# A change to a kernel

A Trainium2 kernel in Tile for eight cores. Each change is traced through the code before it is run; then its result is given, and at the end why.

## The inputs

From the reference program:

~~~python
D_MODEL = 1024
BATCH = 1
SEQ = 1024
DEPTH = 1
CHUNK = 64
RNN_WIDTH = 1024
RNN_HEADS = 8
RNN_HEAD_DIM = RNN_WIDTH // RNN_HEADS
CONV_WIDTH = 4
LRU_C = 8.0
SGU_WIDTH = 1024
SGU_GROUPS = 8
SGU_GROUP_DIM = SGU_WIDTH // SGU_GROUPS
SGU_BLOCK = 2 * CHUNK
D_FF = 3 * D_MODEL
FFN_CONV_WIDTH = 3
N_BRANCHES = 2
N_MOD = 6
EPS = 1e-6
IN_COLS = 2 * RNN_WIDTH + 2 * SGU_WIDTH + N_BRANCHES * D_MODEL
kernel_name = "hybrid_rglru_sgu_convffn_block"
_drawn_inputs = setup_float32
def setup_float32(seed: int = 0) -> dict:
    key = jax.random.key(0)
    ks = jax.random.split(key, 26)
    def nrm(k, shape, scale):
        return jax.random.normal(k, shape, jnp.float32) * scale
    a_c = jax.random.uniform(ks[12], (DEPTH, RNN_WIDTH), jnp.float32, 0.9, 0.999)
    s = a_c ** (1.0 / LRU_C)
    lru_lambda = jnp.log(s) - jnp.log1p(-s)
    return {
        "x": nrm(ks[0], (BATCH, SEQ, D_MODEL), 1.0),
        "c": nrm(ks[1], (BATCH, D_MODEL), 1.0),
        "w_ada": nrm(ks[2], (DEPTH, D_MODEL, N_MOD * D_MODEL), D_MODEL ** -0.5),
        "b_ada": nrm(ks[3], (DEPTH, N_MOD * D_MODEL), 0.02),
        "norm_mix_g": 1.0 + nrm(ks[4], (DEPTH, D_MODEL), 0.05),
        "w_in": nrm(ks[5], (DEPTH, D_MODEL, IN_COLS), D_MODEL ** -0.5),
        "rnn_conv_w": nrm(ks[6], (DEPTH, CONV_WIDTH, RNN_WIDTH), CONV_WIDTH ** -0.5),
        "rnn_conv_b": nrm(ks[7], (DEPTH, RNN_WIDTH), 0.02),
        "lru_w_a": nrm(ks[8], (DEPTH, RNN_HEADS, RNN_HEAD_DIM, RNN_HEAD_DIM), RNN_HEAD_DIM ** -0.5),
        "lru_b_a": nrm(ks[9], (DEPTH, RNN_WIDTH), 0.02),
        "lru_w_x": nrm(ks[10], (DEPTH, RNN_HEADS, RNN_HEAD_DIM, RNN_HEAD_DIM), RNN_HEAD_DIM ** -0.5),
        "lru_b_x": nrm(ks[11], (DEPTH, RNN_WIDTH), 0.02),
        "lru_lambda": lru_lambda,
        "sgu_ln_g": 1.0 + nrm(ks[13], (DEPTH, SGU_WIDTH), 0.05),
        "sgu_ln_b": nrm(ks[14], (DEPTH, SGU_WIDTH), 0.02),
        "sgu_w_s": nrm(ks[15], (DEPTH, SGU_GROUPS, SGU_BLOCK, SGU_BLOCK), SGU_BLOCK ** -0.5),
        "sgu_b_s": 1.0 + nrm(ks[16], (DEPTH, SGU_GROUPS, SGU_BLOCK), 0.1),
        "w_branch_a": nrm(ks[17], (DEPTH, RNN_WIDTH, D_MODEL), RNN_WIDTH ** -0.5),
        "w_branch_b": nrm(ks[18], (DEPTH, SGU_WIDTH, D_MODEL), SGU_WIDTH ** -0.5),
        "w_out": nrm(ks[19], (DEPTH, D_MODEL, D_MODEL), D_MODEL ** -0.5),
        "norm_ffn_g": 1.0 + nrm(ks[20], (DEPTH, D_MODEL), 0.05),
        "w_up": nrm(ks[21], (DEPTH, D_MODEL, 2 * D_FF), D_MODEL ** -0.5),
        "ffn_conv_w": nrm(ks[22], (DEPTH, FFN_CONV_WIDTH, 2 * D_FF), FFN_CONV_WIDTH ** -0.5),
        "ffn_conv_b": nrm(ks[23], (DEPTH, 2 * D_FF), 0.02),
        "w_down": nrm(ks[24], (DEPTH, D_FF, D_MODEL), D_FF ** -0.5),
        "norm_final_g": 1.0 + nrm(ks[25], (D_MODEL,), 0.05),
    }
def setup_float32(seed=0):
    import zlib
    import numpy as np
    out = dict(_drawn_inputs(seed))
    spreads = {}
    factors = {'lru_b_a': 38.301,
     'lru_b_x': 8.0,
     'sgu_ln_g': 6.996,
     'sgu_ln_b': 28.588,
     'ffn_conv_b': 6.072,
     'rnn_conv_b': 3.577,
     'sgu_b_s': 3.564,
     'norm_ffn_g': 2.725}
    for name, (base, spread) in spreads.items():
        noise = np.random.default_rng([zlib.crc32(name.encode()), seed]).standard_normal(out[name].shape)
        drawn = base * np.exp(spread * noise) if base else spread * noise
        out[name] = __import__('jax').numpy.asarray(drawn.astype(out[name].dtype))
    for name, factor in factors.items():
        out[name] = (out[name] * factor).astype(out[name].dtype)
    return out
def setup_inputs():
    return {k: jnp.asarray(v).astype(jnp.bfloat16) for k, v in setup_float32(0).items()}
~~~

## The kernel

This version passes the check below. Parts that the changes do not touch are left out, as marked.

~~~python
from concourse import mybir, bass, masks
from concourse.libnrt import PhysicalAddress, get_dma_mask_from_physical, logical_to_physical_core_id
BF = mybir.dt.bfloat16
F32 = mybir.dt.float32
AF = mybir.ActivationFunctionType
OP = mybir.AluOpType
SH = ("core_a", "core_b", "hbm")
EPS = 1e-6
def input_shard_spec():
    return {
        "rnn_conv_w": (None, None, SH),
        "rnn_conv_b": (None, SH),
        "lru_w_a": (None, SH, None, None),
        "lru_b_a": (None, SH),
        "lru_w_x": (None, SH, None, None),
        "lru_b_x": (None, SH),
        "lru_lambda": (None, SH),
        "sgu_ln_g": (None, SH),
        "sgu_ln_b": (None, SH),
        "sgu_w_s": (None, SH, None, None),
        "sgu_b_s": (None, SH, None),
    }
def kernel(tc, ins, outs):
    nc = tc.nc
    V, S, G, T = nc.vector, nc.scalar, nc.gpsimd, nc.tensor
    out = outs[0]
    def bc(ap, shape):
        return ap.to_broadcast(shape)
    def dep(later, earlier, reason):
        tc.add_manual_dep(
            later.ins, earlier.ins.name,
            mybir.DependencyInfo(mybir.DependencyClass.Sync, mybir.DependencyReason.DATA), reason=reason)
    with tc.sbuf_pool(name="sb", bufs=1) as pool, tc.psum_pool(name="ps", bufs=1) as pp, \
            tc.manual_schedule():
        def tl(shape, dt=BF, name=None, tag=None, bufs=None):
            kw = {}
            if tag is not None:
                kw["tag"] = tag
            if bufs is not None:
                kw["bufs"] = bufs
            return pool.tile(shape, dt, name=name, **kw)
        cnt = [0]
        def ps(tag="mm", shape=(128, 512), bufs=None, dt=F32):
            bufs = {"mm": 5, "bb": 2, "sm": 1}[tag]
            cnt[0] += 1
            return pp.tile(list(shape), dt, name=f"p{cnt[0]}_{tag}", tag=tag, bufs=bufs)
        e0r = tl([128, 8, 2], F32, "e0r")
        e1r = tl([128, 8, 4], F32, "e1r")
        str_ = [tl([128, 8, 24], F32, f"str{w}") for w in range(2)]
        yar = [tl([128, 8, 64], BF, f"yar{w}") for w in range(2)]
        ubr = [tl([128, 8, 64], BF, f"ubr{w}") for w in range(2)]
        tgr = [tl([128, 8, 2, 64], BF, f"tgr{w}") for w in range(2)]
        H2 = [tl([128, 8, 8, 64], BF, f"H2{w}") for w in range(2)]
        acr = [[tl([128, 8, 64], BF, f"acr{w}{j}") for j in range(3)] for w in range(2)]
        shared = [e0r, e1r, *str_, *yar, *ubr, *tgr, *H2, *acr[0], *acr[1]]
        with tc.collective(replica_groups=[list(range(8))], shared_outs=[s[:] for s in shared], sems=27) as cc:
            si = [0]
            groups = {}
            def xch(dst, src, a2a, grp=None, n=1):
                st = groups.setdefault(grp, [None, 0, []]) if grp else [None, 0, []]
                if st[0] is None:
                    st[0] = cc.sems[si[0]]
                    si[0] += 1
                if a2a:
                    pat = dict(rearrange="R p S f -> S p R f")
                else:
                    pat = dict(repeat="R p f -> S p R f")
                st[1] += cc.remote_dma_broadcast_einops(dst, src, remote_sem=st[0], **pat)
                st[2].append(dst)
                if len(st[2]) == n:
                    cc.wait_inc(st[0], st[1], acquire=st[2])
                return cc.last_trigger
            inflight = []
            def load(dst, src, nbytes, lim=1100000):
                d_ = nc.sync.dma_start(out=dst, in_=src)
                tot = nbytes
                for e, nb in reversed(inflight):
                    tot += nb
                    if tot > lim:
                        dep(d_, e, "bounded load depth")
                        break
                inflight.append((d_, nbytes))
                return d_
            X = ins["x"][0]
            wada = ins["w_ada"][0].rearrange("(k p) c -> p k c", p=128)
# ... lines 86 to 102 left out
            S.dma_start(out=rowsL[8:9, :], in_=ins["lru_lambda"][:, :])
            pid = nc.sync.partition_id()
            for w in range(2):
                load(xo[w * 64:(w + 1) * 64, :], xo_src[w, bass.ds(pid * 64, 64), :], 131072)
            ada1 = tl([128, 8, 256], BF, "ada1", tag="ada", bufs=2)
            for hh in range(2):
                load(ada1[:, 4 * hh:4 * hh + 4, :], wada[:, 4 * hh:4 * hh + 4, bass.ds(pid * 256, 256)], 262144,
                     lim=2000000)
            nc.sync.dma_start(out=rowsE[0:8, :], in_=ins["norm_mix_g"][0].rearrange("(a p) -> a p", p=128))
            nc.sync.dma_start(out=rowsE[8:10, :], in_=bada[bass.ds(pid * 2, 2), :])
            w_sec = {}
            winT = tl([128, 6144], BF, "winT", tag="win")
            def load_sec(nm, base, width):
                o = {"xr": 0, "zv": 1024, "gr": 2048, "zu": 3072, "g": 4096}[nm]
                w_sec[nm] = winT[:, o:o + 8 * width].rearrange("p (k c) -> p k c", k=8)
                return [load(w_sec[nm][:, 4 * h:4 * h + 4, :], win[:, 4 * h:4 * h + 4, bass.ds(pid * width + base, width)],
                             256000) for h in range(2)]
            load_sec("xr", 0, 128)
            first_w = load_sec("zv", 3072, 128)[0]
            nc.sync.dma_start(out=lwa[:], in_=ins["lru_w_a"][0, 0])
            nc.sync.dma_start(out=lwx[:], in_=ins["lru_w_x"][0, 0])
            nc.sync.dma_start(out=ws[:], in_=ins["sgu_w_s"][0, 0])
            gr_w = load_sec("gr", 1024, 128)[1]
            load_sec("g", 4096, 256)
            second_w = load_sec("zu", 2048, 128)[0]
            nc.sync.dma_start(out=rowsC[0:8, :], in_=ins["norm_ffn_g"][0].rearrange("(a p) -> a p", p=128))
            nc.sync.dma_start(out=rowsC[8:16, :], in_=ins["norm_final_g"][:].rearrange("(a p) -> a p", p=128))
            nc.sync.dma_start(out=rowsC[16:20, :], in_=bada[bass.ds(pid * 4 + 16, 4), :])
            nc.sync.dma_start(out=fcr[0:3], in_=fcw[:, :, bass.ds(pid * 384, 384)])
            nc.sync.dma_start(out=fcr[3:4], in_=fcb[:, :, bass.ds(pid * 384, 384)])
            def load_big(src, nm, tag):
                wt = tl([128, 8, 1024], BF, nm, tag=tag)
                s = src.rearrange("(k p) c -> p k c", p=128)
                for i in range(8):
                    load(wt[:, i, :], s[:, i, :], 262144)
                return wt
            wB = load_big(ins["w_branch_b"][0], "wB", "wb")
            wA = load_big(ins["w_branch_a"][0], "wA", "wa")
# ... lines 141 to 149 left out
            wu = tl([128, 8, 2, 384], BF, "wu")
            for kk in range(4):
                for s_ in range(2):
                    load(wu[:, 2 * kk:2 * kk + 2, s_, :], wup[:, 2 * kk:2 * kk + 2, s_, bass.ds(pid * 384, 384)],
                         200000)
            ones = tl([128, 512], BF, "ones")
            V.memset(ones[:], 1.0)
            identf = tl([128, 128], F32, "identf")
            masks.make_identity(nc, identf[:])
# ... lines 159 to 163 left out
            V.memset(mhalf[:], -0.5)
            epst = tl([128, 1], F32, "epst")
            V.memset(epst[:], EPS)
            dmy = tl([128, 2], F32, "dmy")
            V.memset(dmy[:], 0.5)
            for i, nm in enumerate(["rnn_conv_b", "lru_b_a", "lru_b_x"]):
                G.dma_start(out=rowsA[4 + i:5 + i, :], in_=ins[nm][:, :])
            G.dma_start(out=rowsA[0:4, :], in_=ins["rnn_conv_w"][0])
            def warm(n):
                p = ps("mm")
                for _ in range(n):
                    T.matmul(p[:], ones[:, 0:128], ones[:], start=True, stop=True)
            S.activation(dmy[:, 1:2], dmy[:, 0:1], AF.Gelu_apprx_tanh)
            warm(4)
            pL = ps("sm", bufs=2, dt=BF, shape=(128, 32))
            T.transpose(pL[:, 0:9], rowsL[:], ident[0:9, 0:9])
            colL = tl([128, 9], F32, "colL")
# ... lines 181 to 190 left out
            def own_rstd(w):
                b = slice(64 * w, 64 * w + 64)
                V.scalar_tensor_tensor(sqj[b, 0:512], xo[b, 0:512], 1.0 / 1024, xo[b, 0:512], OP.mult, OP.mult,
                                       accum_out=ssq[b, 0:1])
                S.activation(sqj[b, 512:1024], xo[b, 512:1024], AF.Square, scale=1.0 / 32, accum_out=ssq[b, 1:2])
                V.scalar_tensor_tensor(ssq[b, 0:1], ssq[b, 0:1], EPS, ssq[b, 1:2], OP.add, OP.add)
                G.tensor_tensor(ssq[b, 0:1], ssq[b, 0:1], mhalf[b, 0:1], OP.pow)
            def own_dg(w):
                b = slice(64 * w, 64 * w + 64)
                V.tensor_scalar(dg[b, :], ident[b, 64 * w:64 * w + 64], ssq[b, 0:1], None, OP.mult)
            own_rstd(0)
            own_dg(0)
            def ada_mm(wt, psum, n, col0):
                for q in range(n):
                    for k in range(8):
                        T.matmul(psum[:, col0 + q:col0 + q + 1], wt[:, k, q * 128:(q + 1) * 128], cact[:, k:k + 1],
                                 start=(k == 0), stop=(k == 7))
            e0s = tl([128, 2], F32, "e0s")
            xn = [tl([128, 8, 64], BF, f"xn{w}", tag="xn", bufs=2) for w in range(2)]
            def own_t(w):
                pn = [ps(t, shape=(128, 128 * n)) for t, n in (("bb", 1), ("mm", 1), ("mm", 2))]
                for k in range(8):
                    i = min(k // 2, 2)
                    T.matmul(pn[i][:, (k - 2 * i) * 64:(k - 2 * i + 1) * 64],
                             xo[64 * w:64 * w + 64, k * 128:(k + 1) * 128],
                             dg[64 * w:64 * w + 64, :], start=True, stop=True)
                return pn
            def own_ev(w, pn):
                r = [p_[:].rearrange("p (a b) -> p a b", b=64) for p_ in pn]
                S.activation(xn[w][:, 0:2, :], r[0], AF.Copy)
                if w == 1:
                    S.activation(xn[w][:, 2:4, :], r[1], AF.Copy)
                else:
                    V.tensor_copy(xn[w][:, 2:4, :], r[1])
                return S.activation(xn[w][:, 4:8, :], r[2], AF.Copy)
            def own_send(w, parts, after=None):
                for i_, (k0, k1) in enumerate(parts):
                    t_ = xch(H2[w][:, :, k0:k1, :].rearrange("p r k t -> p r (k t)"),
                             xn[w][:, k0:k1, :].rearrange("p k t -> p (k t)"), False,
                             *(("n1", 2) if w else ()))
                    if i_ == 0 and after is not None:
                        dep(t_, after, "loads first")
            own_ev(0, own_t(0))
            own_send(0, ((0, 2),))
            pm1 = ps("sm", bufs=2, shape=(128, 8))
            pA = ps("mm", dt=BF, shape=(128, 32))
# ... lines 237 to 243 left out
            pX = ps("bb", dt=BF, shape=(128, 1024), bufs=2)
# ... lines 245 to 260 left out
            hTs = {}
            def modulate(w, k, eng):
                h_ = tl([128, 512], BF, f"hT{w}{k}", tag=f"hT{k}", bufs=2)
                src = H2[w][:, :, k, :]
                dst = h_[:].rearrange("p (r t) -> p r t", t=64)
                if eng is S:
                    S.activation(dst, src, AF.Identity, bias=B1[:, k:k + 1], scale=A1[:, k:k + 1])
                else:
                    eng.tensor_scalar(dst, src, A1[:, k:k + 1], B1[:, k:k + 1], OP.mult, OP.add)
                hTs.setdefault(w, {})[k] = h_
            def sec_mm(w, nm, c0=0):
                p = ps("mm")
                for k in range(8):
                    T.matmul(p[:], w_sec[nm][:, k, c0:c0 + 128], hTs[w][k][:], start=(k == 0), stop=(k == 7))
                return p
# ... lines 276 to 278 left out
            def rnn_halo():
                V.tensor_scalar(hh[:], hx[:], cw[0], None, OP.mult)
                V.scalar_tensor_tensor(hh[:, 0:2], hx[:, 1:3], cw[1], hh[:, 0:2], OP.mult, OP.add)
                V.scalar_tensor_tensor(hh[:, 0:1], hx[:, 2:3], cw[2], hh[:, 0:1], OP.mult, OP.add)
            def rnn_mm(w):
                p = sec_mm(w, "xr")
                c1 = tl([128, 512], BF, f"c1{w}", tag="c1")
                S.activation(c1[:], p[:], AF.Identity, bias=cb, scale=cw[3])
                st8[w]["px"], st8[w]["c1"] = p, c1
            def rnn_cv(w):
                p, c1 = st8[w]["px"], st8[w]["c1"]
                xc = tl([128, 512], BF, f"xc{w}", tag="xc")
                if w == 1:
                    V.tensor_tensor(c1[:, 0:3], c1[:, 0:3], hh[:], OP.add)
                V.scalar_tensor_tensor(c1[:, 1:512], p[:, 0:511], cw[2], c1[:, 1:512], OP.mult, OP.add)
                V.scalar_tensor_tensor(c1[:, 2:512], p[:, 0:510], cw[1], c1[:, 2:512], OP.mult, OP.add)
                V.scalar_tensor_tensor(xc[:, 3:512], p[:, 0:509], cw[0], c1[:, 3:512], OP.mult, OP.add)
                V.tensor_copy(xc[:, 0:3], c1[:, 0:3])
                if w == 0:
                    V.tensor_copy(hx[:], p[:, 509:512])
                st8[w]["xc"] = xc
            def zv_mm(w):
                p = ps("mm")
                hT = hTs[w]
                for kh in range(2):
                    for t in range(4):
                        for k in range(4 * kh, 4 * kh + 4):
                            T.matmul(p[:, t * 128:(t + 1) * 128], hT[k][:, t * 128:(t + 1) * 128],
                                     w_sec["zv"][:, k, :], start=(t == 0 and k == 0), stop=(k == 7),
                                     skip_group_check=True)
                v = tl([128, 4, 128], BF, f"v{w}", tag="v", bufs=2)
                S.activation(v[:].rearrange("p a b -> p (a b)"), p[:], AF.Gelu_apprx_tanh)
                st8[w]["v"] = v
            def zv_stats(w):
                v = st8[w]["v"]
                st = tl([128, 24], F32, f"st{w}", tag="st", bufs=2)
                for t in range(4):
                    V.bn_stats(st[:, t * 6:(t + 1) * 6], v[:, t, :])
                xch(str_[w][:], st[:], False)
# ... lines 318 to 320 left out
                pr = ps("mm")
                T.matmul(pr[:], lwa[:], xc[:], start=True, stop=True)
                pi = ps("mm")
# ... lines 324 to 332 left out
            def rnn_exp(w):
                tr = st8[w]["tr"]
                S.activation(tr[:], tr[:], AF.Exp, bias=sp4[:], scale=sp4[:])
            def rnn_act(w):
                d = st8[w]
                tr, t_ = d["tr"], d["t_"]
                S.activation(t_[:], t_[:], AF.Sqrt, scale=0.25)
            def rnn_c1(w):
                d = st8[w]
                V.scalar_tensor_tensor(d["t_"][:], d["tr"][:], 1.0, d["t_"][:], OP.add, OP.mult)
                V.tensor_tensor(d["t_"][:], d["t_"][:], d["ti"][:], OP.mult)
            def rnn_c2(w):
                d = st8[w]
                h = tl([128, 512], F32, f"h{w}", tag="h")
                init = 0.0 if w == 0 else hcar[:]
                V.tensor_tensor_scan(h[:], d["tr"][:], d["t_"][:], init, OP.mult, OP.add)
                d["h"] = h
            def rnn_c3(w):
                d = st8[w]
                h = d["h"]
                yg = tl([128, 8, 64], BF, f"yg{w}", tag="yg", bufs=1)
                (G, V)[w].tensor_tensor(yg[:].rearrange("p a b -> p (a b)"), h[:], d["gr"][:], OP.mult)
                xch(yar[w][:], yg[:], True, f"b{w}", 3 - w)
                if w == 0:
                    V.tensor_copy(hcar[:], h[:, 511:512])
            def sec(w, nm, c0=0, key=None):
                st8[w]["p" + (key or nm)] = sec_mm(w, nm, c0)
            def gelu_of(w, nm):
                g = tl([128, 512], BF, f"{nm}_{w}", tag=f"gl{nm}", bufs=2)
                S.activation(g[:], st8[w]["p" + nm][:], AF.Gelu_apprx_tanh)
                st8[w][nm] = g
            def gate_mm(w, b):
                sec(w, "g", b * 128, f"g{b}")
            def gate_act(w, b):
                if b == 0:
                    st8[w]["tg"] = tl([128, 8, 2, 64], BF, f"tg{w}", tag="tg", bufs=1)
                tg = st8[w]["tg"]
                p = st8[w][f"pg{b}"]
                S.activation(tg[:, :, b, :], p[:].rearrange("p (s f) -> p s f", f=64), AF.Tanh, scale=0.5)
                if b == 1:
                    xch(tgr[w][:].rearrange("p s b f -> p s (b f)"), tg[:].rearrange("p s b f -> p s (b f)"), True,
                        f"b{w}", 3 - w)
            def sgu_norm1(w):
                mv = tl([128, 4, 2], F32, f"mv{w}", tag="mv")
                rs = tl([128, 4], F32, f"rs{w}", tag="rs")
                for t in range(4):
                    V.bn_aggr(mv[:, t, :], str_[w][:, :, t * 6:(t + 1) * 6])
                V.tensor_scalar(rs[:], mv[:, :, 1], EPS, None, OP.add)
                G.tensor_tensor(rs[:], rs[:], mhalf[:], OP.pow)
                st8[w]["mv"], st8[w]["rs"] = mv, rs
            def sgu_norm2(w):
                v, mv, rs = st8[w]["v"], st8[w]["mv"], st8[w]["rs"]
                for t in range(4):
                    G.tensor_scalar(v[:, t, :], v[:, t, :], mv[:, t, 0:1], rs[:, t:t + 1], OP.subtract, OP.mult)
            def mix_mm(w):
                v = st8[w]["v"]
                p = ps("mm")
                for t in range(4):
                    T.matmul(p[:, t * 128:(t + 1) * 128], v[:, t, :], wsT[:], start=True, stop=True)
                st8[w]["pmix"] = p
            def mix_ev(w):
                p = st8[w]["pmix"]
                sg = tl([128, 512], BF, f"sg{w}", tag="sg")
                V.scalar_tensor_tensor(sg[:].rearrange("p (a b) -> p a b", b=128),
                                       p[:].rearrange("p (a b) -> p a b", b=128), lng,
                                       bc(Cb[:, None, :], [128, 4, 128]), OP.mult, OP.add)
                ub = tl([128, 8, 64], BF, f"ub{w}", tag="ub", bufs=1)
                V.tensor_tensor(ub[:].rearrange("p a b -> p (a b)"), sg[:], st8[w]["zu"][:], OP.mult)
                xch(ubr[w][:], ub[:], True, *((f"b{w}", 3) if w == 0 else ()))
            for k, e_ in enumerate((V, V, V, G, V, V, V, V)):
                modulate(0, k, e_)
            own_dg(1)
            for i, nm in enumerate(["sgu_ln_g", "sgu_ln_b"]):
                G.dma_start(out=rowsB[i:1 + i, :], in_=ins[nm][:, :])
            G.dma_start(out=bsr[:], in_=ins["sgu_b_s"][0])
# ... lines 408 to 411 left out
            V.tensor_scalar(sp4[:], sp[:], -4.0, None, OP.mult)
            pP = ps("sm", dt=BF, shape=(128, 16))
            T.transpose(pP[:, 0:7], rowsA[:], ident[0:7, 0:7])
            colA = tl([128, 10], F32, "colA")
# ... lines 416 to 433 left out
            rnn_exp(0)
            pW = ps("sm", dt=BF, shape=(128, 136))
            T.transpose(pW[:, 0:128], ws[:], ident[:])
            T.transpose(pW[:, 128:130], rowsB[:], ident[0:2, 0:2])
# ... lines 438 to 440 left out
            gate_mm(0, 0)
            pC = ps("sm", bufs=2, shape=(128, 256))
            T.matmul(pC[:, 0:128], ones[:, 0:128], wsT[:], start=True, stop=True)
            T.matmul(pC[:, 128:256], ones[0:1, 0:128], bsr[:], start=True, stop=True)
            Cb = tl([128, 128], F32, "Cb")
            V.tensor_copy(Cb[:], pC[:, 128:256])
            V.scalar_tensor_tensor(Cb[:], pC[:, 0:128], lnb, Cb[:], OP.mult, OP.add)
            for k, e_ in enumerate((G, G, G, G, V, V, V, V)):
                modulate(1, k, e_)
            gate_act(0, 0)
# ... lines 451 to 453 left out
            sgu_norm2(0)
            rnn_act(0)
            rnn_c1(0)
            sec(0, "zu")
            pD = ps("sm", bufs=2, dt=BF, shape=(128, 64))
            T.transpose(pD[:, 0:20], rowsC[:], ident[0:20, 0:20])
            for i in range(6):
                T.transpose(pD[:, 20 + 4 * i:24 + 4 * i], fcr[:, i // 3, (i % 3) * 128:(i % 3 + 1) * 128],
                            ident[0:4, 0:4])
            colC = tl([128, 44], F32, "colC")
            V.tensor_copy(colC[:], pD[:, 0:44])
            gelu_of(0, "zu")
            rnn_mm(1)
            mix_mm(0)
            rnn_c2(0)
            rnn_c3(0)
            mix_ev(0)
            rnn_cv(1)
            zv_mm(1)
            zv_stats(1)
            sec(1, "gr")
            gelu_of(1, "gr")
            rnn_b(1)
            rnn_exp(1)
            rnn_act(1)
            sec(1, "zu")
            gelu_of(1, "zu")
            x2 = [tl([128, 8, 64], F32, f"x2{w}") for w in range(2)]
            r64 = lambda a: a.rearrange("p (a b) -> p a b", b=64)
            f3 = lambda a: a.rearrange("p a b c -> p (a b) c")
            def ws_half(p, wt, rhs, h, ms=range(4)):
                for m in ms:
                    for k in range(8):
                        T.matmul(p[:, m * 64:(m + 1) * 64], wt[:, k, (4 * h + m) * 128:(4 * h + m + 1) * 128],
                                 rhs[:, k, :], start=(k == 0), stop=(k == 7))
            mp = {}
            hs = (slice(0, 4), slice(4, 8))
            def branch_mm(w, b, halves=(0, 1), ms=range(4)):
                for h in halves:
                    if ms[0] == 0:
                        p = ps(("bb", "mm")[h], shape=(128, 256))
                        mp[(w, b, h)] = r64(p[:])
                        mp[(w, b, h, "p")] = p
                    ws_half(mp[(w, b, h, "p")], (wA, wB)[b], (yar, ubr)[b][w], h, ms)
            mpart = {}
            def m_mul(w, b, i, last=False):
                if i == 0:
                    mpart[(w, b)] = tl([128, 8, 64], F32, f"m{b}{w}", tag="F", bufs=3)
                    if last:
                        mp[w] = tl([128, 8, 64], BF, f"mm{w}", tag="m", bufs=2)
                tg = f3(tgr[w][:, 4 * b:4 * b + 4])
                V.scalar_tensor_tensor(mpart[(w, b)][:, hs[i], :], tg[:, hs[i], :], 1.0, mp[(w, b, i)], OP.add, OP.mult)
            def m_add(w, b, i):
                V.tensor_tensor(mp[w][:, hs[i], :], mpart[(w, b)][:, hs[i], :], mpart[(w, 1 - b)][:, hs[i], :], OP.add)
            def merge(w, b, last):
                for i in range(2):
                    m_mul(w, b, i, last)
                    if last:
                        m_add(w, b, i)
            def outproj(w):
                po = [ps(t, shape=(128, 256)) for t in ("bb", "mm")]
                for ph in ((0, 0), (0, 1), (1, 0), (1, 1)):
                    kh, mh = ph
                    for m in range(4):
                        for k in range(4 * kh, 4 * kh + 4):
                            T.matmul(po[mh][:, m * 64:(m + 1) * 64],
                                     wO[:, k, (4 * mh + m) * 128:(4 * mh + m + 1) * 128], mp[w][:, k, :],
                                     start=(m == 0 and k == 0), stop=(k == 7), skip_group_check=True)
                mp[(w, "o")] = po
            def addres(dst, po, gate, res, sq, nm):
                for i, h in enumerate(hs):
                    t1 = tl([128, 4, 64], F32, f"{nm}{i}", tag="H", bufs=2)
                    V.tensor_tensor(t1[:], r64(po[i][:]), bc(gate[:, h, None], [128, 4, 64]), OP.mult)
                    V.tensor_tensor(dst[:, h, :], t1[:], res[:, h, :], OP.add)
                    S.activation(sq[:, h, :], dst[:, h, :], AF.Square)
            def resid(w):
                sq = tl([128, 8, 64], BF, f"sq{w}", tag="sq", bufs=2)
                addres(x2[w], mp[(w, "o")], hg1, xoT[:, :, w, :], sq, f"bt{w}")
                mp[(w, "sq")] = sq
            def ymul(w):
                y = tl([128, 8, 64], F32, f"y{w}", tag="F", bufs=3)
                V.tensor_tensor(y[:], x2[w][:], bc(A2[:, :, None], [128, 8, 64]), OP.mult)
                mp[(w, "y")] = y
            def ssum(w):
                p = ps("sm", bufs=2, shape=(128, 64))
                for k in range(8):
                    T.matmul(p[:], ones[:, 0:128], mp[(w, "sq")][:, k, :], start=(k == 0), stop=(k == 7))
                rb = tl([128, 64], F32, f"rb{w}", tag="rb", bufs=2)
                S.activation(rb[:], p[:], AF.Sqrt, bias=epst[:], scale=1.0 / 1024)
                V.reciprocal(rb[:], rb[:])
                mp[(w, "rb")] = rb
                mp[(w, "h2")] = tl([128, 8, 64], BF, f"h2{w}", tag="h2", bufs=1)
            def h2_mul(w, h):
                y = mp[(w, "y")]
                V.tensor_tensor(y[:, h, :], y[:, h, :], bc(mp[(w, "rb")][:, None, :], [128, 4, 64]), OP.mult)
            def h2_add(w, h):
                h2 = mp[(w, "h2")]
                for k in range(h.start, h.stop):
                    op = S.activation(h2[:, k, :], mp[(w, "y")][:, k, :], AF.Identity, bias=B2[:, k:k + 1])
                xch(H2[w][:, :, h, :].rearrange("p r k t -> p r (k t)"),
                    h2[:, h, :].rearrange("p k t -> p (k t)"), False, *(("h1", 2) if w else ()))
                return op
            def h2_(w):
                for h in hs:
                    h2_mul(w, h)
                    h2_add(w, h)
# ... lines 560 to 564 left out
            B2 = tl([128, 8], F32, "B2")
            g2 = tl([128, 8], F32, "g2")
            r4 = lambda a: a.rearrange("p (a b) -> p a b", b=4)
            branch_mm(0, 0)
            merge(0, 1, False)
            merge(0, 0, True)
            pm2 = ps("sm", bufs=2, shape=(128, 8))
            for hh in range(2):
                ada_mm(ada2[hh], pm2, 2, 2 * hh)
            e1s = tl([128, 4], F32, "e1s")
            V.scalar_tensor_tensor(e1s[:], pm2[:, 0:4], 0.5, colC[:, 16:20], OP.mult, OP.add)
            xch(e1r[:], e1s[:], False)
            gate_mm(1, 0)
            gate_act(1, 0)
# ... lines 579 to 584 left out
            gate_act(1, 1)
            S.activation(dmy[:, 1:2], dmy[:, 0:1], AF.Sqrt)
            V.tensor_scalar(r4(hg1[:]), e1r[:, 0:2, :], 0.5, None, OP.mult)
            V.tensor_copy(r4(B2[:]), e1r[:, 2:4, :])
            V.scalar_tensor_tensor(r4(A2[:]), e1r[:, 4:6, :], 1.0, r4(colC[:, 0:8]), OP.add, OP.mult)
            V.tensor_copy(r4(g2[:]), e1r[:, 6:8, :])
            outproj(0)
            resid(0)
# ... lines 593 to 599 left out
            branch_mm(1, 0)
            h2_mul(0, hs[0])
            h2_add(0, hs[0])
            h2_mul(0, hs[1])
            h2_op = h2_add(0, hs[1])
            m_mul(1, 0, 0, True)
            m_add(1, 0, 0)
            m_mul(1, 0, 1)
            m_add(1, 0, 1)
            outproj(1)
            resid(1)
            wD = [None] * 3
            def load_down(j, tag):
                wt = tl([128, 8, 1024], BF, f"wD{j}", tag=tag)
                s = ins["w_down"][0].rearrange("(r j p) c -> j p r c", j=3, p=128)
                for i in range(8):
                    d_ = load(wt[:, i, :], s[j, :, i, :], 262144)
                    if i == j == 0:
                        dep(d_, h2_op, "exchange first")
                wD[j] = wt
            load_down(0, "wa")
            load_down(1, "wb")
            load_down(2, "wo")
            halo = [None] * 6
            zbs, cvs = {}, {}
            cc4 = lambda i, t: colC[:, 20 + 4 * i + t:21 + 4 * i + t]
            def up_mm(w, j, s_):
                i = s_ * 3 + j
                n = 6 * w + 2 * j + s_
                p = ps("mm")
                for k in range(8):
                    T.matmul(p[:], wu[:, k, s_, j * 128:(j + 1) * 128], H2[w][:, :, k, :],
                             start=(k == 0), stop=(k == 7))
                a = tl([128, 512], BF, f"fa{w}{i}", tag=["c1", "xc", "ti", "fa"][n % 4])
                S.activation(a[:], p[:], AF.Identity, bias=cc4(i, 3), scale=cc4(i, 2))
                zbs[(w, i)] = (p, a)
            def up_cv(w, j, s_):
                i = s_ * 3 + j
                p, a = zbs[(w, i)]
                if w == 1:
                    V.scalar_tensor_tensor(a[:, 0:1], halo[i][:, 1:2], cc4(i, 1), a[:, 0:1], OP.mult, OP.add)
                    V.scalar_tensor_tensor(a[:, 0:2], halo[i][:], cc4(i, 0), a[:, 0:2], OP.mult, OP.add)
                V.scalar_tensor_tensor(a[:, 1:512], p[:, 0:511], cc4(i, 1), a[:, 1:512], OP.mult, OP.add)
                V.scalar_tensor_tensor(a[:, 2:512], p[:, 0:510], cc4(i, 0), a[:, 2:512], OP.mult, OP.add)
                if w == 0:
                    halo[i] = tl([128, 2], F32, f"halo{i}")
                    V.tensor_copy(halo[i][:], p[:, 510:512])
                cvs[(w, i)] = a
            def up_gelu(w, j):
                g = tl([128, 512], BF, f"fg{w}{j}", tag=["sg", "fg"][(3 * w + j) % 2])
                S.activation(g[:], cvs[(w, j)][:], AF.Gelu_apprx_tanh)
                cvs[(w, j, "g")] = g
            def up_mul(w, j):
                ac = tl([128, 8, 64], BF, f"ac{w}{j}", tag="ac", bufs=3)
                V.tensor_tensor(ac[:].rearrange("p a b -> p (a b)"), cvs[(w, j, "g")][:], cvs[(w, 3 + j)][:], OP.mult)
                xch(acr[w][j][:], ac[:], True)
            def phaseC(w, j):
                up_mm(w, j, 0)
                up_cv(w, j, 0)
                up_mm(w, j, 1)
                up_gelu(w, j)
                up_cv(w, j, 1)
                up_mul(w, j)
            def down(p, w, j):
                nm = 8 // len(p)
                for m in range(8):
                    for k in range(8):
                        T.matmul(p[m // nm][:, (m % nm) * 64:(m % nm + 1) * 64],
                                 wD[j][:, k, m * 128:(m + 1) * 128], acr[w][j][:, k, :],
                                 start=(j == 0 and m % nm == 0 and k == 0), stop=(j == 2 and k == 7),
                                 skip_group_check=True)
            late = []
            xz = [tl([128, 8, 64, 2], BF, f"xz{w}") for w in range(2)]
            f2 = lambda a: a.rearrange("p a b -> p (a b)")
            def final_a(w, p):
                sq = tl([128, 8, 64, 2], BF, f"fsq{w}", tag="fsq", bufs=1)
                n, nm = len(p), 8 // len(p)
                for i in range(n):
                    h = slice(nm * i, nm * i + nm)
                    hf = (nm * i) // 4
                    x3 = xz[w][:, h, :, hf]
                    if w == 1 and i == n - 1:
                        for m in range(nm):
                            V.scalar_tensor_tensor(xz[w][:, nm * i + m, :, hf], p[i][:, m * 64:(m + 1) * 64],
                                                   g2[:, nm * i + m:nm * i + m + 1], x2[w][:, nm * i + m, :],
                                                   OP.mult, OP.add)
                        S.activation(sq[:, h, :, 0], x3, AF.Square)
                        V.tensor_tensor(sq[:, h, :, 1], x3, x3, OP.mult)
                    else:
                        t1 = tl([128, nm, 64], F32, f"ft{w}{i}", tag="H", bufs=2)
                        V.tensor_tensor(t1[:], r64(p[i][:]), bc(g2[:, h, None], [128, nm, 64]), OP.mult)
                        V.tensor_tensor(x3, t1[:], x2[w][:, h, :], OP.add)
                        for d in range(2):
                            S.activation(sq[:, h, :, d], x3, AF.Square)
                return sq
            def final_b(w, sq):
                pt = [ps("mm", shape=(128, 256)) for _ in range(2)]
                p2 = ps("sm", bufs=2, shape=(128, 8))
                for ks in (range(6), range(6, 8)):
                    for k in ks:
                        hf, kk = k // 4, k % 4
                        T.matmul(pt[kk // 2][:, (kk % 2) * 128:(kk % 2 + 1) * 128], f2(xz[w][:, k]),
                                 dgF[:, k, :], start=(kk % 2 == 0 and hf == 0), stop=(hf == 1),
                                 skip_group_check=True)
                    for k in ks:
                        T.matmul(p2[:, 0:1], f2(sq[:, k]), ones[:, 0:1], start=(k == 0), stop=(k == 7))
                rv = tl([128, 1], F32, f"frv{w}", tag="frv", bufs=2)
                S.activation(rv[:], p2[:, 0:1], AF.Sqrt, bias=epst[:], scale=1.0 / 1024)
                V.reciprocal(rv[:], rv[:])
                o = tl([128, 512], BF, f"o{w}", tag="o", bufs=1)
                S.activation(o[:, 0:256], pt[0][:], AF.Copy, scale=rv[:])
                V.tensor_scalar(o[:, 256:512], pt[1][:], rv[:], None, OP.mult)
                fr = H2[w][:].rearrange("p r k t -> p r (k t)")
                grps = (((1, 8),),) if w == 0 else (((4, 5),), ((5, 6), (1, 2)), ((2, 3),), ((6, 7), (3, 4)), ((7, 8),))
                sems = cc.sems[si[0]:si[0] + len(grps)]
                si[0] += len(grps)
                for arm in tc.SwitchCoreId([mybir.EngineType.Pool], n=256):
                    rank = arm.logical % 8
                    phys = [logical_to_physical_core_id(arm.logical - rank + r, arm.node_id_4, trn_type="TRN2")
                            for r in range(8)]
                    mask = [get_dma_mask_from_physical(p_, phys[0]) for p_ in phys]
                    pa = PhysicalAddress.from_phys(phys[0])
                    for sem, grp in zip(sems, grps):
                        if rank == 0:
                            cc.wait_inc(sem, sum(bin(mask[r]).count("1") for r0, r1 in grp for r in range(r0, r1)),
                                        acquire=[fr[:, r0:r1, :] for r0, r1 in grp])
                        elif any(r0 <= rank < r1 for r0, r1 in grp):
                            cc.remote_dma(fr[:, rank, :], o[:], remote_sem=sem, pid=pa.pnc,
                                          routing_id=pa.rid, dma_engine_mask=mask[rank])
                for n_, (r0, r1) in enumerate(((0, 1), *(g_ for grp in grps for g_ in grp))):
                    dst = out[0, w * 512 + r0 * 64:w * 512 + r1 * 64, :].rearrange("(r i) (h c) -> (i h) r c", i=64, h=2)
                    src = o[:, None, :] if r0 == 0 else fr[:, r0:r1, :]
                    eng = (nc.sync, nc.scalar)[w * (n_ % 2)]
                    if w == 1 and r0:
                        late.append((eng, dst, src))
                    else:
                        eng.dma_start(out=dst, in_=src)
            up_mm(0, 0, 0)
            ssum(1)
            S.activation(dmy[:, 1:2], dmy[:, 0:1], AF.Gelu_apprx_tanh)
            ymul(1)
            up_cv(0, 0, 0)
            up_mm(0, 0, 1)
            h2_(1)
            up_gelu(0, 0)
            up_cv(0, 0, 1)
            up_mul(0, 0)
            dgF = tl([128, 8, 128], BF, "dgF")
            for w in range(2):
                G.memset(xz[w][:], 0.0)
            for k in range(8):
                G.tensor_scalar(dgF[:, k, :], ident[:], colC[:, 8 + k:9 + k], None, OP.mult)
            phaseC(0, 1)
            phaseC(0, 2)
            phaseC(1, 0)
            phaseC(1, 1)
            pd0 = [ps(t, shape=(128, 256)) for t in ("bb", "mm")]
            down(pd0, 0, 0)
            phaseC(1, 2)
            down(pd0, 0, 1)
            down(pd0, 0, 2)
            f0 = final_a(0, pd0)
            pd1 = [ps(t, shape=(128, 128)) for t in ("bb", "mm", "mm", "bb")]
            down(pd1, 1, 0)
            final_b(0, f0)
            down(pd1, 1, 1)
            down(pd1, 1, 2)
            f1 = final_a(1, pd1)
            final_b(1, f1)
        for eng, dst, src in late:
            eng.dma_start(out=dst, in_=src)
~~~

## The check

Each version is built for the chip and then run in the instruction-level simulator with its race detector on. The run must end, and the outputs must be finite and agree with the reference within bounds. A version can fail by a data race, a semaphore race, a deadlock, NaN or inf, wrong values, a read of memory that it has not written, or a refusal by the build. The simulator fills memory that was never written with NaN and refuses most reads of bytes that still belong to an earlier tile. Tile gives a tile its slot at its first write; tiles of one tag take their slots in the order in which the code first writes them, while other ready work may be reordered; a deadlock over slots is found when the kernel is built. The race detector takes semaphore waits and drains, with what follows from them, as order. Queue order serves between TensorE's matmuls and transposes, except in the row-tile case below; on another engine it does not order a compute instruction's write after an earlier compute instruction's read, whatever the distance. It also counts as data races, when nothing orders them, two engines on one PSUM bank and 32-partition quadrant, reads included; two matmuls from different row tiles of one tiling mode into one bank and quadrant; and two Pool instructions in which different Q7 cores both read or both write the same 16 partitions, the cores being counted from each operand's start partition. A wait on an engine's compute instruction covers its earlier compute instructions. Most reads of SBUF or PSUM bytes last written under another tensor's name are refused, padding included.

## Change 1, to the kernel above

~~~diff
--- before.py
+++ after.py
@@ -50,10 +50,13 @@
         yar = [tl([128, 8, 64], BF, f"yar{w}") for w in range(2)]
         ubr = [tl([128, 8, 64], BF, f"ubr{w}") for w in range(2)]
         tgr = [tl([128, 8, 2, 64], BF, f"tgr{w}") for w in range(2)]
-        H2 = [tl([128, 8, 8, 64], BF, f"H2{w}") for w in range(2)]
-        acr = [[tl([128, 8, 64], BF, f"acr{w}{j}") for j in range(3)] for w in range(2)]
-        shared = [e0r, e1r, *str_, *yar, *ubr, *tgr, *H2, *acr[0], *acr[1]]
-        with tc.collective(replica_groups=[list(range(8))], shared_outs=[s[:] for s in shared], sems=27) as cc:
+        Ht = tl([128, 2, 8, 8, 64], BF, "Ht")
+        H2 = [Ht[:, w] for w in range(2)]
+        acX = [tl([128, 8, 128], BF, f"acX{j}") for j in range(3)]
+        frA = Ht[0:80].rearrange("p w r k t -> p (w r k t)").rearrange("p (r c) -> p r c", c=1024)
+        frB = tl([96, 8, 512], BF, "frB")
+        shared = [e0r, e1r, *str_, *yar, *ubr, *tgr, Ht, *acX, frB]
+        with tc.collective(replica_groups=[list(range(8))], shared_outs=[s[:] for s in shared], sems=29) as cc:
             si = [0]
             groups = {}
             def xch(dst, src, a2a, grp=None, n=1):
@@ -478,7 +481,8 @@
             rnn_act(1)
             sec(1, "zu")
             gelu_of(1, "zu")
-            x2 = [tl([128, 8, 64], F32, f"x2{w}") for w in range(2)]
+            x2t = tl([128, 8, 128], F32, "x2t")
+            x2 = [x2t[:, :, 64 * w:64 * w + 64] for w in range(2)]
             r64 = lambda a: a.rearrange("p (a b) -> p a b", b=64)
             f3 = lambda a: a.rearrange("p a b c -> p (a b) c")
             def ws_half(p, wt, rhs, h, ms=range(4)):
@@ -651,8 +655,11 @@
                 cvs[(w, j, "g")] = g
             def up_mul(w, j):
                 ac = tl([128, 8, 64], BF, f"ac{w}{j}", tag="ac", bufs=3)
-                V.tensor_tensor(ac[:].rearrange("p a b -> p (a b)"), cvs[(w, j, "g")][:], cvs[(w, 3 + j)][:], OP.mult)
-                xch(acr[w][j][:], ac[:], True)
+                op = V.tensor_tensor(ac[:].rearrange("p a b -> p (a b)"), cvs[(w, j, "g")][:], cvs[(w, 3 + j)][:],
+                                     OP.mult)
+                if w == 1 and j == 2:
+                    dep(op, fz, "receive buffer cleared")
+                xch(acX[j][:, :, 64 * w:64 * w + 64], ac[:], True)
             def phaseC(w, j):
                 up_mm(w, j, 0)
                 up_cv(w, j, 0)
@@ -660,57 +667,24 @@
                 up_gelu(w, j)
                 up_cv(w, j, 1)
                 up_mul(w, j)
-            def down(p, w, j):
-                nm = 8 // len(p)
+            def down(p, t0, t1, j):
+                nm, n = 8 // len(p), t1 - t0
                 for m in range(8):
                     for k in range(8):
-                        T.matmul(p[m // nm][:, (m % nm) * 64:(m % nm + 1) * 64],
-                                 wD[j][:, k, m * 128:(m + 1) * 128], acr[w][j][:, k, :],
+                        T.matmul(p[m // nm][:, (m % nm) * n:(m % nm + 1) * n],
+                                 wD[j][:, k, m * 128:(m + 1) * 128], acX[j][:, k, t0:t1],
                                  start=(j == 0 and m % nm == 0 and k == 0), stop=(j == 2 and k == 7),
                                  skip_group_check=True)
             late = []
-            xz = [tl([128, 8, 64, 2], BF, f"xz{w}") for w in range(2)]
             f2 = lambda a: a.rearrange("p a b -> p (a b)")
-            def final_a(w, p):
-                sq = tl([128, 8, 64, 2], BF, f"fsq{w}", tag="fsq", bufs=1)
-                n, nm = len(p), 8 // len(p)
-                for i in range(n):
-                    h = slice(nm * i, nm * i + nm)
-                    hf = (nm * i) // 4
-                    x3 = xz[w][:, h, :, hf]
-                    if w == 1 and i == n - 1:
-                        for m in range(nm):
-                            V.scalar_tensor_tensor(xz[w][:, nm * i + m, :, hf], p[i][:, m * 64:(m + 1) * 64],
-                                                   g2[:, nm * i + m:nm * i + m + 1], x2[w][:, nm * i + m, :],
-                                                   OP.mult, OP.add)
-                        S.activation(sq[:, h, :, 0], x3, AF.Square)
-                        V.tensor_tensor(sq[:, h, :, 1], x3, x3, OP.mult)
-                    else:
-                        t1 = tl([128, nm, 64], F32, f"ft{w}{i}", tag="H", bufs=2)
-                        V.tensor_tensor(t1[:], r64(p[i][:]), bc(g2[:, h, None], [128, nm, 64]), OP.mult)
-                        V.tensor_tensor(x3, t1[:], x2[w][:, h, :], OP.add)
-                        for d in range(2):
-                            S.activation(sq[:, h, :, d], x3, AF.Square)
-                return sq
-            def final_b(w, sq):
-                pt = [ps("mm", shape=(128, 256)) for _ in range(2)]
-                p2 = ps("sm", bufs=2, shape=(128, 8))
-                for ks in (range(6), range(6, 8)):
-                    for k in ks:
-                        hf, kk = k // 4, k % 4
-                        T.matmul(pt[kk // 2][:, (kk % 2) * 128:(kk % 2 + 1) * 128], f2(xz[w][:, k]),
-                                 dgF[:, k, :], start=(kk % 2 == 0 and hf == 0), stop=(hf == 1),
-                                 skip_group_check=True)
-                    for k in ks:
-                        T.matmul(p2[:, 0:1], f2(sq[:, k]), ones[:, 0:1], start=(k == 0), stop=(k == 7))
-                rv = tl([128, 1], F32, f"frv{w}", tag="frv", bufs=2)
-                S.activation(rv[:], p2[:, 0:1], AF.Sqrt, bias=epst[:], scale=1.0 / 1024)
+            xa = tl([128, 8, 80], BF, "xa")
+            xb = tl([128, 8, 48, 2], BF, "xb")
+            def final_rstd(p2, n, nm):
+                rv = tl([n, 1], F32, nm)
+                S.activation(rv[:], p2[0:n, 0:1], AF.Sqrt, bias=epst[0:n, :], scale=1.0 / 1024)
                 V.reciprocal(rv[:], rv[:])
-                o = tl([128, 512], BF, f"o{w}", tag="o", bufs=1)
-                S.activation(o[:, 0:256], pt[0][:], AF.Copy, scale=rv[:])
-                V.tensor_scalar(o[:, 256:512], pt[1][:], rv[:], None, OP.mult)
-                fr = H2[w][:].rearrange("p r k t -> p r (k t)")
-                grps = (((1, 8),),) if w == 0 else (((4, 5),), ((5, 6), (1, 2)), ((2, 3),), ((6, 7), (3, 4)), ((7, 8),))
+                return rv
+            def send0(fr, o, grps):
                 sems = cc.sems[si[0]:si[0] + len(grps)]
                 si[0] += len(grps)
                 for arm in tc.SwitchCoreId([mybir.EngineType.Pool], n=256):
@@ -726,11 +700,76 @@
                         elif any(r0 <= rank < r1 for r0, r1 in grp):
                             cc.remote_dma(fr[:, rank, :], o[:], remote_sem=sem, pid=pa.pnc,
                                           routing_id=pa.rid, dma_engine_mask=mask[rank])
+            def finalA_a(p):
+                sq = tl([128, 8, 80], BF, "fsqA")
+                for i, h in enumerate(hs):
+                    t1 = tl([128, 4, 80], F32, f"ftA{i}", tag="HA", bufs=2)
+                    V.tensor_tensor(t1[:], p[i][:].rearrange("p (a b) -> p a b", b=80),
+                                    bc(g2[:, h, None], [128, 4, 80]), OP.mult)
+                    V.tensor_tensor(xa[:, h, :], t1[:], x2t[:, h, 0:80], OP.add)
+                    S.activation(sq[:, h, :], xa[:, h, :], AF.Square)
+                return sq
+            def finalA_b(sq):
+                pt = [ps("mm", shape=(128, 512)) for _ in range(2)]
+                p2 = ps("sm", bufs=2, shape=(128, 8))
+                for k in range(8):
+                    T.matmul(pt[k // 4][0:80, (k % 4) * 128:(k % 4 + 1) * 128], xa[:, k, :], dgF[:, k, :],
+                             start=True, stop=True)
+                for k in range(8):
+                    T.matmul(p2[0:80, 0:1], sq[:, k, :], ones[:, 0:1], start=(k == 0), stop=(k == 7))
+                rv = final_rstd(p2, 80, "frvA")
+                o = tl([80, 1024], BF, "oA")
+                S.activation(o[:, 0:512], pt[0][0:80, :], AF.Copy, scale=rv[:])
+                V.tensor_scalar(o[:, 512:1024], pt[1][0:80, :], rv[:], None, OP.mult)
+                send0(frA, o, (((1, 4),), ((4, 6),), ((6, 8),)))
+                for r0, r1 in ((0, 1), (1, 4), (4, 6), (6, 8)):
+                    src = o[:, None, :] if r0 == 0 else frA[:, r0:r1, :]
+                    for b, i0, i1 in ((0, 0, 64), (512, 64, 80)):
+                        dst = out[0, b + r0 * 64:b + r1 * 64, :].rearrange("(r i) c -> i r c", i=64)
+                        nc.sync.dma_start(out=dst[0:i1 - i0], in_=src[i0:i1])
+            def finalB_a(p):
+                sq = tl([128, 8, 48, 2], BF, "fsqB")
+                for i in range(4):
+                    h, hf = slice(2 * i, 2 * i + 2), i // 2
+                    x3 = xb[:, h, :, hf]
+                    if i == 3:
+                        for m in range(2):
+                            V.scalar_tensor_tensor(xb[:, 2 * i + m, :, hf], p[i][:, m * 48:(m + 1) * 48],
+                                                   g2[:, 2 * i + m:2 * i + m + 1], x2t[:, 2 * i + m, 80:128],
+                                                   OP.mult, OP.add)
+                        S.activation(sq[:, h, :, 0], x3, AF.Square)
+                        V.tensor_tensor(sq[:, h, :, 1], x3, x3, OP.mult)
+                    else:
+                        t1 = tl([128, 2, 48], F32, f"ftB{i}", tag="HB", bufs=2)
+                        V.tensor_tensor(t1[:], p[i][:].rearrange("p (a b) -> p a b", b=48),
+                                        bc(g2[:, h, None], [128, 2, 48]), OP.mult)
+                        V.tensor_tensor(x3, t1[:], x2t[:, h, 80:128], OP.add)
+                        for d in range(2):
+                            S.activation(sq[:, h, :, d], x3, AF.Square)
+                return sq
+            def finalB_b(sq):
+                pt = [ps("mm", shape=(128, 256)) for _ in range(2)]
+                p2 = ps("sm", bufs=2, shape=(128, 8))
+                for ks in (range(6), range(6, 8)):
+                    for k in ks:
+                        hf, kk = k // 4, k % 4
+                        T.matmul(pt[kk // 2][0:96, (kk % 2) * 128:(kk % 2 + 1) * 128], f2(xb[:, k]),
+                                 dgF[:, k, :], start=(kk % 2 == 0 and hf == 0), stop=(hf == 1),
+                                 skip_group_check=True)
+                    for k in ks:
+                        T.matmul(p2[0:96, 0:1], f2(sq[:, k]), ones[:, 0:1], start=(k == 0), stop=(k == 7))
+                rv = final_rstd(p2, 96, "frvB")
+                o = tl([96, 512], BF, "oB")
+                S.activation(o[:, 0:256], pt[0][0:96, :], AF.Copy, scale=rv[:])
+                V.tensor_scalar(o[:, 256:512], pt[1][0:96, :], rv[:], None, OP.mult)
+                grps = (((4, 5),), ((5, 6), (1, 2)), ((2, 3),), ((6, 7), (3, 4)), ((7, 8),))
+                send0(frB, o, grps)
                 for n_, (r0, r1) in enumerate(((0, 1), *(g_ for grp in grps for g_ in grp))):
-                    dst = out[0, w * 512 + r0 * 64:w * 512 + r1 * 64, :].rearrange("(r i) (h c) -> (i h) r c", i=64, h=2)
-                    src = o[:, None, :] if r0 == 0 else fr[:, r0:r1, :]
-                    eng = (nc.sync, nc.scalar)[w * (n_ % 2)]
-                    if w == 1 and r0:
+                    dst = out[0, 512 + r0 * 64 + 16:512 + r0 * 64 + 64, :].rearrange(
+                        "(r i) (h c) -> (i h) r c", i=48, h=2)
+                    src = o[:, None, :] if r0 == 0 else frB[:, r0:r1, :]
+                    eng = (nc.sync, nc.scalar)[n_ % 2]
+                    if r0:
                         late.append((eng, dst, src))
                     else:
                         eng.dma_start(out=dst, in_=src)
@@ -745,26 +784,25 @@
             up_cv(0, 0, 1)
             up_mul(0, 0)
             dgF = tl([128, 8, 128], BF, "dgF")
-            for w in range(2):
-                G.memset(xz[w][:], 0.0)
+            G.memset(xb[:], 0.0)
+            fz = G.memset(frB[:], 0.0)
             for k in range(8):
                 G.tensor_scalar(dgF[:, k, :], ident[:], colC[:, 8 + k:9 + k], None, OP.mult)
             phaseC(0, 1)
             phaseC(0, 2)
             phaseC(1, 0)
             phaseC(1, 1)
-            pd0 = [ps(t, shape=(128, 256)) for t in ("bb", "mm")]
-            down(pd0, 0, 0)
             phaseC(1, 2)
-            down(pd0, 0, 1)
-            down(pd0, 0, 2)
-            f0 = final_a(0, pd0)
-            pd1 = [ps(t, shape=(128, 128)) for t in ("bb", "mm", "mm", "bb")]
-            down(pd1, 1, 0)
-            final_b(0, f0)
-            down(pd1, 1, 1)
-            down(pd1, 1, 2)
-            f1 = final_a(1, pd1)
-            final_b(1, f1)
+            pdA = [ps(t, shape=(128, 320)) for t in ("bb", "mm")]
+            for j in range(3):
+                down(pdA, 0, 80, j)
+            fA = finalA_a(pdA)
+            pdB = [ps(t, shape=(128, 96)) for t in ("bb", "mm", "mm", "bb")]
+            down(pdB, 80, 128, 0)
+            finalA_b(fA)
+            down(pdB, 80, 128, 1)
+            down(pdB, 80, 128, 2)
+            fB = finalB_a(pdB)
+            finalB_b(fB)
         for eng, dst, src in late:
             eng.dma_start(out=dst, in_=src)
~~~

### Trace

1. Hunks in the diff's order.
   - Shared tiles: `H2` becomes two views of `Ht`. Six `acr` tiles become three `acX` tiles of `[128, 8, 128]`. `frA` is a view of `Ht[0:80]`, `frB` is a new `[96, 8, 512]` tile, and `sems` goes from 27 to 29.
   - `x2` becomes two views of `x2t`.
   - `up_mul` writes a 64-column half of `acX[j]`, and one V instruction gains a dependency on `fz`.
   - `down` takes a token range. `final_a`/`final_b` give way to an A part (80 tokens) and a B part (48 tokens); `xa`, `xb` and tags `HA`, `HB` are new.
   - A's groups are `(1,4)`, `(4,6)`, `(6,8)`; B keeps the five old groups.
   - Main sequence: `xz` memsets become `xb` and `frB` memsets, and `phaseC(1, 2)` now precedes every `down`.

2. Views of `Ht`. Per partition it holds 2·8·8·64 = 8192 elements, and `c=1024` gives exactly 8 rows, so `frA` is `[80, 8, 1024]`. `H2[0]` is flat 0..4095 and `H2[1]` is 4096..8191. Uses such as `H2[w][:, :, k0:k1, :]` and `H2[w][:, :, k, :]` still see `[128, 8, 8, 64]`. The `(k t)` merge stays contiguous because k has step 64.

3. Semaphores. Formerly the final sends took 1 + 5 = 6; now they take 3 + 5 = 8. The other `xch` calls are unchanged in number: each `acX` half still has its own semaphore. 27 + 2 = 29 matches. The waits use popcounts of `mask[r]` for r in each group: ranks 1,2,3, then 4,5, then 6,7 for A, each rank once. B names 4, 5, 1, 2, 6, 3, 7, each once.

4. Can a remote A write reach core 0's `Ht` while its PE still reads `H2[1]`? Row 4 of `frA` begins at flat 4096, which is `H2[1]`. The sender needs `oA`, hence `down(pdA, 0, 80, j)` for j = 0..2. Columns 64..79 of `acX[2]` come from the w=1 exchange, which contains core 0's piece. Core 0 sends that after `up_mul(1, 2)`, which needs `up_cv(1, 2, 1)`, which reads the PSUM of `up_mm(1, 2, 1)`, the last reader of `Ht` on PE. A wait on that matmul covers the earlier ones. The path is closed by semaphores.

5. Row r of `frA` overlays bytes that other ranks wrote in the h2 exchange (row 1 lies over ranks 2 and 3 of `H2[0]`). Core 0 acquired those writes before `up_mm` read them, so the chain of step 4 orders old writes before new ones. The tensor name is `Ht` throughout.

6. `frB`: who writes first? `fz = G.memset(frB[:], 0.0)` clears all 96 partitions on every core, so late stores on cores other than 0 read zeros rather than unwritten bytes. Can a remote B write come before the memset on core 0? `dep(op, fz, ...)` makes `up_mul(1, 2)` wait for it, its result is sent to every core, and B needs columns 80..127 of `acX[2]`. The order is fz, V, exchange, remote down, remote send. `fz` is bound before `phaseC(1, 2)`, and earlier calls skip that line.

7. `acX` layout. Destination `acX[j][:, :, 64w:64w+64]` is `[128, 8, 64]`, matching the source. Each rank's row is 64 elements at step 128. Both halves are acquired before A reads 0..79; B's range lies in the w=1 half.

8. `down` by hand. A: nm = 4, n = 80; m = 0 writes 0:80, m = 3 writes 240:320, m = 4 starts the second tile. 320 fp32 is 1280 B, within a bank. B: nm = 2, n = 48; m = 7 writes columns 48:96 of tile 3. `start` occurs at j = 0, k = 0, m % nm == 0 only. The Trainium skill's PSUM page says this clears the bank's bits in the written quadrants, so the later column ranges first overwrite and then accumulate.

9. PSUM slots: `ps` gives mm 5, bb 2, sm 1. `pdA` takes bb and mm; `pdB` takes bb, mm, mm, bb. `pdB[3]` needs `pdA[0]`'s slot, freed by `finalA_a`, which depends only on finished A matmuls. A's `pt` makes five mm tiles counting `pdA[1]`. B's `pt` is first written after `finalB_a` in the code, and the mm slots of `pdA[1]` and A's `pt` are freed by `finalA_a` and `finalA_b`, which do not wait for it. `p2` of B waits for A's Sqrt. No cycle.

10. A's arithmetic. `xa[:, k, :]` is stationary `[128, 80]` and `dgF[:, k, :]` is moving, giving `[80, 128]` at columns (k % 4)·128 of `pt[k // 4]`. Four `start=True` writes to one bank clear bits only, and nothing accumulates there. `p2[0:80]` accumulates 8 squares. Only partitions 0:80 are read back, so 80..95 do not matter.

11. B's arithmetic. `xb[:, k]` flattened is 96 columns (i h), with zero in the other half from the memset. k = 0 starts `pt[0]`, k = 2 starts `pt[1]`, and k = 4..7 add hf = 1 rows. `finalB_a` writes k = 0..3 at hf = 0 and 4..7 at hf = 1. Both copies of `sq` are written, so every (i h) row gets the whole sum.

12. Output rows. A stores partitions 0..63 to rows r·64 + i and 64..79 to rows 512 + r·64 + 0..15. B stores to 512 + r·64 + 16..63, with (i h) = 96 partitions and 512 columns each. Together 64 + 16 + 48 = 128 tokens per rank, disjoint. Rank 0 uses `o[:, None, :]`, so row 0 of `frA` and `frB` is never needed.

13. `x2t`: `resid(0)` writes 0:64 and `resid(1)` writes 64:128 before both finals; `ymul` and `addres` take the views by ordinary slicing. `epst[0:n, :]` and `rv` match the partition counts 80 and 96.

14. Hang across cores? Core 0's Pool waits in `send0` for A, and each sender needs only the `acX` exchanges, all issued before that wait. Sync stores of A wait behind the same acquires, and B's first store follows them on sync. Nothing in A waits on B's sends or stores.

15. Space. Added: frB 8192, xa 1280, xb 1536, fsqA 1280, fsqB 1536, oA 2048, oB 1024, HA 2560, HB 768 = 20224 B. Removed: xz 4096, fsq 2048, o 1024 = 7168 B. Net growth is about 13056 B per partition. The printed large tiles (weights 49152, win 12288, wu 12288, Ht 16384, hT 16384, ada 8192 and the rest) come to roughly 200 KB before the change, with the dtypes of `tr`, `t_`, `xoT` and `sqj` in lines left out. About 208 KiB = 212992 B is usable, so the total lands near the limit and cannot be formed exactly. This stays a real uncertainty, not a finding.

16. Weighing. The riskiest new access is the remote write into `Ht` through `frA`, closed by `acX[j][:, k, t0:t1]` with t1 = 80 reaching into the w=1 half. The second is `frB`, closed by `dep(op, fz, "receive buffer cleared")`. Slots, banks, counts and row maps agree. The remaining doubt is a refusal for lack of SBUF space. The forecast is a pass.

Verdict before the run: it passes the check (chance of passing: 75 in 100).

### Result

The version passed the check.

## Why change 1 passed

A near version read memory that it had not written, or went out of bounds:

~~~text
concourse.bass_interp.WorkerFailure: Worker process crashed during simulation: 2 (exit code 1), 3 (exit code 1), 4 (exit code 1), 5 (exit code 1), 6 (exit code 1), 7 (exit code 1), 8 (exit code 1)
Worker 2 raised RuntimeError: Attempt to read data for sbuf tensor frB_116 (id: 20) accessed memory that's uninitialized
(The other workers' errors are in this exception's `raised`, and on stderr.)
~~~

From that version to this one:

~~~diff
--- before.py
+++ after.py
@@ -656,5 +656,8 @@
             def up_mul(w, j):
                 ac = tl([128, 8, 64], BF, f"ac{w}{j}", tag="ac", bufs=3)
-                V.tensor_tensor(ac[:].rearrange("p a b -> p (a b)"), cvs[(w, j, "g")][:], cvs[(w, 3 + j)][:], OP.mult)
+                op = V.tensor_tensor(ac[:].rearrange("p a b -> p (a b)"), cvs[(w, j, "g")][:], cvs[(w, 3 + j)][:],
+                                     OP.mult)
+                if w == 1 and j == 2:
+                    dep(op, fz, "receive buffer cleared")
                 xch(acX[j][:, :, 64 * w:64 * w + 64], ac[:], True)
             def phaseC(w, j):
@@ -783,4 +786,5 @@
             dgF = tl([128, 8, 128], BF, "dgF")
             G.memset(xb[:], 0.0)
+            fz = G.memset(frB[:], 0.0)
             for k in range(8):
                 G.tensor_scalar(dgF[:, k, :], ident[:], colC[:, 8 + k:9 + k], None, OP.mult)
~~~

The place most likely to break was `frB`. Formerly the final receive buffer was `H2[w]`, which the earlier exchanges had filled on every core; `frB` is a new tile. In `send0` only rank 0 announces the arrivals and only the other ranks send, all towards core 0, so on the other seven cores nothing remote ever lands in `frB`. The stores after the switch, built from `frB[:, r0:r1, :]`, stand outside the arms and run on every core. The near version lacks `fz` and its dependency, and its message fits: workers 2 to 8 crashed, and worker 2 reports a read of `frB_116` that is uninitialized.

Here `fz = G.memset(frB[:], 0.0)` gives every core written bytes. That adds a second hazard on core 0: a peer's write could meet the clearing. `dep(op, fz, "receive buffer cleared")` closes it, since `up_mul(1, 2)` then sends only after the memset, and every peer's B rows need columns 80 to 127 of `acX[2]`, which include core 0's piece. `frA` needs no clearing, because it lies over `Ht`, filled by the exchanges. The deciding rule, that unwritten bytes may as a rule not be read, comes from the stated check and the message.

On a chip. No chip run of this version is shown, and a pass in the simulator leaves that open.

The trace in hindsight. Step 6 decided it: it names both the unwritten read on cores other than 0 and the race of the memset with the remote writes, and closes each with the right line.

Step 14 is false in "Core 0's Pool waits in `send0` for A": `cc.wait_inc` there executes nothing and only declares a count, which later accesses of the acquired rows wait for. The conclusion of no hang stands.

Step 15 left the space total open, partly on left-out dtypes; the pass settles that it fits. The sums 20224, 7168 and 13056 recount correctly. Step 9's closing of slots is also confirmed by the build.

To carry over. When a receive buffer that only one core is sent is moved from a reused tile to a new one, check what the other cores' unconditional stores read from it, and that any clearing is ordered before the first remote write.
